# A change to a kernel

A Trainium2 kernel in raw Bass. Each change is traced through the code before it is run; then its result is given, and at the end why.

## The inputs

From the reference program:

~~~python
D_MODEL = 1024
BATCH = 1
SEQ = 128
DEPTH = 1
DEC_BATCH = 1
DEC_SEQ = 1024
PAST_LEN = 256
GRID_W = 64
D_MIX = D_MODEL
POOL_W = D_MIX // 2
POOL_WINDOWS = (2, 4, 8, 16)
N_POOL_GROUPS = 4
POOL_GROUP_DIM = POOL_W // N_POOL_GROUPS
MLSTM_W = D_MIX - POOL_W
MLSTM_HEADS = 4
MLSTM_HEAD_DIM = MLSTM_W // MLSTM_HEADS
QK_CONV_W = 3
CHUNK = 64
D_FF = 2816
N_GATE_COLS = 4 * MLSTM_HEADS
IN_COLS = POOL_W + 4 * MLSTM_W + N_GATE_COLS
ALPHA = (2.0 * DEPTH) ** 0.25
BETA = (8.0 * DEPTH) ** -0.25
LN_EPS = 1e-5
kernel_name = 'hybrid_pool_mlstm_diffusion_step'
_drawn_inputs = setup_inputs
def setup_inputs(seed: int = 0) -> dict:
    key = jax.random.key(seed)
    ks = jax.random.split(key, 26)
    f32 = jnp.float32
    def nrm(k, shape, s):
        return jax.random.normal(k, shape, f32) * s
    H, DH = MLSTM_HEADS, MLSTM_HEAD_DIM
    gate_base = jnp.array([0.0, 3.0, 0.0, 3.0], f32)[None, :, None]
    return {
        'x_prompt': nrm(ks[0], (BATCH, SEQ, D_MODEL), 1.0),
        'x_sample': nrm(ks[1], (DEC_BATCH, DEC_SEQ, D_MODEL), 1.0),
        'c': nrm(ks[2], (DEC_BATCH, D_MODEL), 1.0),
        'state_C': nrm(ks[3], (DEC_BATCH, DEPTH, 2, H, DH, DH), DH ** -0.5),
        'state_n': nrm(ks[4], (DEC_BATCH, DEPTH, 2, H, DH), 0.5),
        'state_m': nrm(ks[5], (DEC_BATCH, DEPTH, 2, H), 1.0),
        'c_ctx': nrm(ks[6], (D_MODEL,), 1.0),
        'w_ada': nrm(ks[7], (DEPTH, D_MODEL, 6 * D_MODEL), D_MODEL ** -0.5),
        'b_ada': nrm(ks[8], (DEPTH, 6 * D_MODEL), 0.02),
        'w_in': nrm(ks[9], (DEPTH, D_MODEL, IN_COLS), D_MODEL ** -0.5),
        'b_gates': (gate_base + nrm(ks[10], (DEPTH, 4, H), 0.5)).reshape(DEPTH, N_GATE_COLS),
        'w_qk_conv': nrm(ks[11], (DEPTH, QK_CONV_W, 2 * MLSTM_W), QK_CONV_W ** -0.5),
        'hn_g': 1.0 + nrm(ks[12], (DEPTH, MLSTM_W), 0.05),
        'w_pool': nrm(ks[13], (DEPTH, N_POOL_GROUPS, POOL_GROUP_DIM, POOL_GROUP_DIM), POOL_GROUP_DIM ** -0.5),
        'pool_scale': 1.0 + nrm(ks[14], (DEPTH, POOL_W), 0.05),
        'w_out': nrm(ks[15], (DEPTH, D_MIX, D_MODEL), BETA * D_MIX ** -0.5),
        'ln1_g': 1.0 + nrm(ks[16], (DEPTH, D_MODEL), 0.05),
        'ln1_b': nrm(ks[17], (DEPTH, D_MODEL), 0.02),
        'w_up': nrm(ks[18], (DEPTH, D_MODEL, 2 * D_FF), D_MODEL ** -0.5),
        'w_dw': nrm(ks[19], (DEPTH, 3, 3, D_FF), 1.0 / 3.0),
        'b_dw': nrm(ks[20], (DEPTH, D_FF), 0.02),
        'w_down': nrm(ks[21], (DEPTH, D_FF, D_MODEL), BETA * D_FF ** -0.5),
        'ln2_g': 1.0 + nrm(ks[22], (DEPTH, D_MODEL), 0.05),
        'ln2_b': nrm(ks[23], (DEPTH, D_MODEL), 0.02),
    }
def setup_inputs(seed=0):
    import zlib
    import numpy as np
    out = dict(_drawn_inputs(seed))
    spreads = {}
    factors = {'state_C': 8.0,
     'state_n': 8.0,
     'state_m': 8.0,
     'hn_g': 8.0,
     'pool_scale': 4.685,
     'ln1_b': 2.748,
     'b_dw': 8.0,
     'ln2_b': 2.913}
    for name, (base, spread) in spreads.items():
        noise = np.random.default_rng([zlib.crc32(name.encode()), seed]).standard_normal(out[name].shape)
        drawn = base * np.exp(spread * noise) if base else spread * noise
        out[name] = __import__('jax').numpy.asarray(drawn.astype(out[name].dtype))
    for name, factor in factors.items():
        out[name] = (out[name] * factor).astype(out[name].dtype)
    return out
~~~

## The kernel

This version passes the check below. Parts that the changes do not touch are left out, as marked.

~~~python
import concourse.bass as bass
from concourse import mybir
import numpy as np
from contextlib import ExitStack
F32 = mybir.dt.float32
F32R = mybir.dt.float32r
ALU = mybir.AluOpType
ACT = mybir.ActivationFunctionType
P = 128
DM = 1024
KT = DM // P
LAT, CTX = 1024, 128
T = LAT + CTX
NT = T // P
LT = NT - 1
GN = 384
NG = T // GN
GT = GN // P
# ... lines 19 to 21 left out
FF = 2816
FT = FF // P
NGATE = 16
ALPHA = 2.0 ** 0.25
EPS = 1e-5
QK_SCALE = float(P) ** -0.5
UC = 512
RAWN = 4
NPROJ = 16
N_ACT_TAP = 6
U_LO = 28
U_C = 2 * NPROJ
U_OUT = U_C + 2 * H
# ... lines 35 to 40 stand in the diff
N_ADA1 = 2 * DM // AC
N_ADA = 6 * DM // AC
ADA1_RING = 6
ADA_AT = 2 * 6 * KT
NTAP = 9
# ... lines 46 to 57 left out
def layer(nc, x_prompt, x_sample, c, state_C, state_n, state_m, c_ctx, w_ada, b_ada, w_in, b_gates,
          w_qk_conv, hn_g, w_pool, pool_scale, w_out, ln1_g, ln1_b, w_up, w_dw, b_dw, w_down,
          ln2_g, ln2_b, inv_count, y_prompt, y_sample, new_C, new_n, new_m, scan_rows, gate_rows, pool_out, x1_rows):
    with ExitStack() as stack, nc.allow_non_contiguous_dma(reason="normaliser column of the state, stabiliser rows"):
        def sem(name):
            return stack.enter_context(nc.semaphore(name))
        top = [(nc.sbuf_base + 63) // 64 * 64]
        def place(name, shape, at=None, dt=F32):
            size = 4 * int(np.prod(shape[1:]))
            if at is None:
                at = top[0]
                top[0] = (at + size + 31) // 32 * 32
            return nc.alloc_sbuf_tensor_at(name, shape, dt, offset=(at + 31) // 32 * 32)
        raw = place("raw", [P, RAWN, UC])
        whi = place("whi", [P, 2, UC], dt=F32R)
        wlo = place("wlo", [P, 2, UC], dt=F32R)
# ... lines 74 to 78 left out
        neghalf = place("neghalf", [P, H, 1])
        one11 = place("one11", [P, 1])
        pick = place("pick", [P, 2, 2])
        stats = place("stats", [P, 4, 12])
        mv = place("mv", [P, 4, 2])
        rstd = place("rstd", [P, 4, 1])
# ... lines 85 to 117 left out
        top[0] = work_at + 16 * T
        cs_at = top[0]
        Cs = place("Cs", [P, 2, H, P + 1])
        tok = place("tok", [P, 3, P])
# ... lines 122 to 138 left out
        top[0] = tmp_at
# ... lines 140 to 149 left out
        top[0] = M0 + 2 * big
# ... lines 151 to 156 left out
        grows = place("grows", [P, 2, DM], top[0] - 4 * T)
        acc = place("acc", [P, T])
        hm2_at = top[0]
        hm2 = place("hm2", [P, KT, P])
        top[0] = hm2_at
        ushi = place("ushi", [P, 2, GN], dt=F32R)
        uslo = place("uslo", [P, 2, GN], dt=F32R)
        assert top[0] <= nc.sbuf_usable_end, (top[0], nc.sbuf_usable_end)
        u = place("u", [P, FT, T], M0)
        top[0] = M0 + 4 * FT * T
        zt = place("zt", [P, 4, DM])
# ... lines 168 to 174 stand in the diff
        dve_chain, act_chain, pool_chain = sem("dve_chain"), sem("act_chain"), sem("pool_chain")
        rows_in, rowsd_in, bg_in, wg_in = sem("rows_in"), sem("rowsd_in"), sem("bg_in"), sem("wg_in")
        inv_in, m0_in, wpl_in, cs_in = sem("inv_in"), sem("m0_in"), sem("wpl_in"), sem("cs_in")
# ... lines 178 to 185 left out
        var_ready, rstd_ready, xn_ready, pe_xT = sem("var_ready"), sem("rstd_ready"), sem("xn_ready"), sem("pe_xT")
# ... lines 187 to 195 left out
        both = range(2)
# ... lines 197 to 199 left out
        pe_s, p_ready, pe_kt, kw_ready = ([sem(f"{n}{d}") for d in both] for n in ("pe_s", "p_ready", "pe_kt", "kw_ready"))
        pe_num, num_used, pe_u, u_used = ([sem(f"{n}{d}") for d in both] for n in ("pe_num", "num_used", "pe_u", "u_used"))
# ... lines 202 to 205 left out
        mixhi_ready, mixlo_ready = sem("mixhi_ready"), sem("mixlo_ready")
        pe_grows, growT_ready, gate_out, grows_in, ln_in = (sem("pe_grows"), sem("growT_ready"), sem("gate_out"),
            sem("grows_in"), sem("ln_in"))
# ... lines 209 to 221 stand in the diff
            count = [0]
            def link(ins):
                count[0] += 1
                ins.then_inc(semaphore, 1)
                engine.wait_ge(semaphore, count[0])
            return link
        def x_rows(x_s, x_p, t):
            return x_s[0, t * P:(t + 1) * P, :] if t < LT else x_p[0, :, :]
        def who(t):
            return int(t >= LT)
        def bc(ap, shape):
            return ap.to_broadcast(shape)
        def times(b):
            return len(range(b, NT, 4))
        def grp(g):
            return slice(g * GN, (g + 1) * GN)
# ... lines 238 to 246 left out
        N_GM = NT - 2
        def out_bank(g, i):
            return (2 * GT * g + i) % 8
        def down_bank(g, i):
            return (2 * GT * g + i + 6) % 8
        def lo_ready(n):
            pool_mix, pool_up, dve_down = U_OUT - U_LO, (U_OUT + U_UP) // 2 - U_LO, (U_UP - U_OUT) // 2 + U_LO
            if n < U_LO:
                return wlo_dve, n + 1
            if n < U_OUT:
                return wlo_pool, n - U_LO + 1
            if n < U_UP:
# ... lines 259 to 266 stand in the diff
            if n >= RAWN:
                wait_lo(eng, n - RAWN)
        def h_bank(ck):
            return 5 if ck < LT else 7
        def raw_wait(eng, n):
            eng.wait_ge(raw_in[n % RAWN], 16 * (n // RAWN + 1))
# ... lines 273 to 275 left out
        def _(sp):
# ... lines 277 to 387 left out
            def load_out(n):
                wait_raw_free(sp, n)
                j = n - U_OUT
                k, half = (j // 2) % KT, j % 2
# ... lines 392 to 399 left out
            def load_x(t):
                if t >= 4:
                    sp.wait_ge(y_out[t % 4], 16 * (t // 4))
                    sp.wait_ge(tb_ready, t - 3)
                sp.dma_start(yt[:, t % 4, :], x_rows(x_sample, x_prompt, t)).then_inc(y_in[t % 4], 16)
# ... lines 405 to 414 stand in the diff
                    for d in both:
                        sp.wait_ge(pe_kt[d], NSTEP)
                        sp.wait_ge(pe_s[d], NSTEP)
                    row, vector = ((0, ln1_g), (1, ln1_b))[n - U_OUT - 5]
                    sp.dma_start(lnrows[:, row, :], vector[0].partition_broadcast(P)).then_inc(ln_in, 16)
                if n == U_OUT + 8:
# ... lines 421 to 427 stand in the diff
                    load_x(n - U_OUT - 12)
                if g >= 1:
# ... lines 430 to 443 left out
            def load_up(i, col):
                for q in range(4):
                    if i is None:
                        wait_raw_free(sp, U_UP + q)
                    else:
                        free, count = lo_ready(U_UP + q)
                        sp.wait_ge(free, 4 * i + (count - RAWN))
                    unit = up_v[:, (q % 2) * KT // 2:(q % 2 + 1) * KT // 2, bass.ds(col + (FF if q < 2 else 0), P)]
                    sp.dma_start(raw[:, q, :].rearrange("p (k n) -> p k n", k=KT // 2), unit).then_inc(raw_in[q], 16)
            load_up(None, 0)
            for t in range(NT - GT, NT):
# ... lines 455 to 504 stand in the diff
            mm = nc.tensor.matmul
            pe.wait_ge(ident_ready, 2)
# ... lines 507 to 822 left out
            def up_tile(i, first=False):
                for q in range(2 if first else 0, 4):
                    ready, count = lo_ready(U_UP + q)
                    pe.wait_ge(ready, 4 * i + count)
                    if q == 0:
                        pe.wait_ge(g_out, i)
                    if q == 2:
                        if first:
                            pe.wait_ge(g_out, 1)
                            pe.wait_ge(hm2_act, NT)
                        else:
                            pe.wait_ge(u_ready, i)
                    for g in range(NG):
                        for k in range(KT // 2):
                            kk = (q % 2) * KT // 2 + k
                            for a, b in ((whi, h2hi), (whi, h2lo), (wlo, h2hi)):
                                last = mm(ps[:, 3 * (q // 2) + g, 0:GN], a[:, q % 2, k * P:(k + 1) * P], b[:, kk, grp(g)],
                                          start=(kk == 0 and a is whi and b is h2hi), stop=(kk == KT - 1 and a is wlo))
                    last.then_inc(pe_unit, 1)
            pe.wait_ge(out_used, 2 * NT)
# ... lines 843 to 875 stand in the diff
            fn = nc.scalar.activation
            def hi(n):
                raw_wait(act, n)
                if n >= 2:
                    act.wait_ge(pe_unit, n - 1)
                fn(whi[:, n % 2, :], raw[:, n % RAWN, :], ACT.Copy).then_inc(whi_ready, 1)
            act.wait_ge(rows_in, 7 * 16)
            fn(rowsv[0:V_BADA, :], rowsv[0:V_BADA, :], ACT.Silu).then_inc(rows_silu, 1)
            act.wait_ge(pe_rows, 1)
            fn(colv[:, :], ps[:, 7, 0:NV], ACT.Copy).then_inc(cols_ready, 1)
            half = NTAP * FT // 2
# ... lines 887 to 1029 left out
            def up_tile(i, first=False, last_tile=False):
                for q in range(4):
                    m = q + 2
                    act.wait_ge(raw_in[m % 4], 16 * i + 16 * (U_UP // 4 + 1 + m // 4))
                    act.wait_ge(pe_unit, 4 * i + (U_UP + q + 1))
                    fn(whi[:, m % 2, :], raw[:, m % 4, :], ACT.Copy).then_inc(whi_ready, 1)
                    if q == 1:
                        g0 = 4 if first else 0
                        if not first:
                            act.wait_ge(conv_ready, i)
                        fn(gs[:, :].rearrange("p (g n) -> p g n", g=NG), ps[:, g0:g0 + 3, 0:GN], ACT.Copy).then_inc(g_out, 1)
                if not last_tile:
                    gelu(i)
            def gelu(i):
                act.wait_ge(conv_ready, 1 * i + 1)
                fn(acc[:, :], acc[:, :], ACT.Gelu_apprx_tanh, bias=taps[:, NTAP:NTAP + 1]).then_inc(gelu_ready, 1)
            up_tile(0, first=True)
# ... lines 1047 to 1076 stand in the diff
            nc.gpsimd.memset(ident[:, :], 0.0).then_inc(ident_ready, 1)
            pool.wait_ge(ident_ready, 1)
            nc.gpsimd.affine_select(out=ident[:, :], in_=ident[:, :], compare_op=ALU.not_equal, fill=1.0, base=0,
                                    pattern=[[-1, P]], channel_multiplier=1).then_inc(ident_ready, 1)
            def sub_hi(out, full, hi_part):
                return nc.gpsimd.tensor_tensor(out, full, hi_part.bitcast(F32), ALU.subtract)
# ... lines 1083 to 1092 left out
            tt = nc.gpsimd.tensor_tensor
# ... lines 1094 to 1143 left out
            def lo(n):
                pool.wait_ge(whi_ready, n + 1)
                sub_hi(wlo[:, n % 2, :], raw[:, n % RAWN, :], whi[:, n % 2, :]).then_inc(wlo_pool, 1)
# ... lines 1147 to 1168 left out
            for s in range(NSTEP):
# ... lines 1170 to 1179 left out
                for _ in range(n_fin):
                    pool.wait_ge(hvar_ready, fin + 1)
                    tt(rsh[:, fin % 2, :, :], mvh[:, fin % 2, :, 1:2], neghalf[:, :, :], ALU.pow).then_inc(hrstd_ready, 1)
# ... lines 1183 to 1186 left out
            pool.wait_ge(hvar_ready, fin + 1)
            tt(rsh[:, fin % 2, :, :], mvh[:, fin % 2, :, 1:2], neghalf[:, :, :], ALU.pow).then_inc(hrstd_ready, 1)
            def mix_lo(g):
# ... lines 1190 to 1197 stand in the diff
                sub_hi(h2lo[:, :, chunk(t)], hm2[:, :, :], h2hi[:, :, chunk(t)]).then_inc(h2lo_ready, 1)
            def gain_mult(buf, t, rows, count):
                pool.wait_ge(lnorm, count)
                tt(buf[:, t % 4, :], buf[:, t % 4, :], rows[:, 0, :], ALU.mult).then_inc(g_mult, 1)
            def gain_add(buf, t, rows, count, done):
                pool.wait_ge(g_mult, count)
                tt(buf[:, t % 4, :], buf[:, t % 4, :], rows[:, 1, :], ALU.add).then_inc(done, 1)
            for g in range(NG):
                if g == 1:
                    pool.wait_ge(ln_in, 32)
                j0, t0 = 2 * GT * (g - 1), GT * (g - 1)
# ... lines 1209 to 1225 left out
            j0, a, b = 2 * GT * (NG - 1), NT - 3, NT - 2
# ... lines 1227 to 1236 left out
            def up_tile(i):
                for q in range(4):
                    m = q + 2
                    pool.wait_ge(whi_ready, 4 * i + (U_UP + m + 1))
                    sub_hi(wlo[:, m % 2, :], raw[:, m % 4, :], whi[:, m % 2, :]).then_inc(wlo_pool, 1)
            with pool.Fori(0, FT - 1) as i:
# ... lines 1243 to 1290 stand in the diff
            v = nc.vector
            tt, tsc, stt = v.tensor_tensor, v.tensor_scalar, v.scalar_tensor_tensor
# ... lines 1293 to 1297 left out
            v.memset(neghalf[:, :, :], -0.5).then_inc(consts_ready, 1)
            def norm_stats(buf, slot, count, ready, load, load_count):
                dve.wait_ge(load, load_count)
                for b in range(2):
                    ins = v.bn_stats(stats[:, slot, 6 * b:6 * b + 6], buf[:, b * 512:(b + 1) * 512])
# ... lines 1303 to 1305 left out
            def normalise(out, buf, slot, ready, count):
                dve.wait_ge(ready, count)
                return tsc(out, buf, mv[:, slot, 0:1], rstd[:, slot, :], ALU.subtract, ALU.mult)
# ... lines 1309 to 1329 left out
            def lo(n):
                dve.wait_ge(whi_ready, n + 1)
                tt(wlo[:, n % 2, :], raw[:, n % RAWN, :], whi[:, n % 2, :].bitcast(F32), ALU.subtract).then_inc(wlo_dve, 1)
# ... lines 1333 to 1592 left out
            def residual(t, buf, tmp, rows, out_sem, out_count, used, before):
                g, i = t // GT, t % GT
                dve.wait_ge(y_in[t % 4], 16 * (t // 4 + 1 + before * times(t % 4)))
                for half in range(2):
                    dve.wait_ge(out_sem, out_count(g, i, half))
                    cols = slice(half * 512, (half + 1) * 512)
                    tt(tmp[:, cols], ps[:, (down_bank if before else out_bank)(g, 2 * i + half), :], rows[:, who(t), cols], ALU.mult).then_inc(used, 1)
                dve.wait_ge(used, 2 * (t + 1))
                link(stt(buf[:, t % 4, :], buf[:, t % 4, :], ALPHA, tmp[:, :], ALU.mult, ALU.add))
            def ln_stats(buf):
                slot = nst[0] % 4
                for b in range(2):
# ... lines 1605 to 1614 stand in the diff
                    dve.wait_ge(pe_yT, t // GT * GT)
                residual(t, yt, tb, grows, pe_unit, lambda g, i, half: U_OUT + (g + 1) * KT * 2, out_used, 0)
            def norm1(t):
                ln_norm(yt[:, t % 4, :], yt[:, t % 4, :], 2 * GT * (t // GT) + t % GT).then_inc(lnorm, 1)
            def stats2(t):
                dve.wait_ge(x1_ready, t + 1)
# ... lines 1621 to 1628 left out
            def gain_both(buf, t, rows, count, done):
                dve.wait_ge(lnorm, count)
                link(tt(buf[:, t % 4, :], buf[:, t % 4, :], rows[:, 0, :], ALU.mult))
                tt(buf[:, t % 4, :], buf[:, t % 4, :], rows[:, 1, :], ALU.add).then_inc(done, 1)
            for g in range(NG):
                if g == 1:
                    dve.wait_ge(grows_in, 32)
                a, b, c_ = (GT * (g - 1) + i for i in range(GT))
# ... lines 1637 to 1662 left out
            a, b, c_ = range(NT - GT, NT)
            dve.wait_ge(ln_in, 32)
            j0 = 2 * GT * (NG - 1)
# ... lines 1666 to 1687 left out
            norm_second(c_, 5)
            dve.wait_ge(h2lo_ready, c_)
            h2_lo(c_)
            lat3 = [x[:, 0:LAT].rearrange("p (r w) -> p r w", w=GRID_W) for x in (gs, acc)]
            others = [(dy, dx) for dx in (-1, 0, 1) for dy in (-1, 0, 1) if (dy, dx) != (0, 0)]
# ... lines 1693 to 1699 stand in the diff
                dve.wait_ge(g_out, i + 1)
                v.tensor_copy(taps[:, 0:NTAP], dwc[:, :].rearrange("p (t f) -> p t f", f=FT)[:, :, bass.ds(i, 1)])
                step(v.tensor_copy(taps[:, NTAP:NTAP + 1], colv[:, bass.ds(i + V_BDW, 1)]), 1)
                step(tsc(acc[:, :], gs[:, :], taps[:, 4:5], None, ALU.mult), 2)
                for m, (dy, dx) in enumerate(others):
# ... lines 1705 to 1708 left out
                for dx in (-1, 1):
                    co, ci = shifted(CTX, dx)
                    ins = stt(acc[:, LAT:T][:, co], gs[:, LAT:T][:, ci], taps[:, 4 + dx:5 + dx], acc[:, LAT:T][:, co],
                              ALU.mult, ALU.add)
                    if dx < 0:
# ... lines 1714 to 1721 stand in the diff
                   acc[:, :].rearrange("p (g n) -> p g n", g=NG), ps[:, 3:6, 0:GN], ALU.mult).then_inc(u_ready, 1)
            up_tile(0)
            for b in range(4):
# ... lines 1725 to 1776 stand in the diff
_OUTS = [(1, CTX, DM), (1, LAT, DM), (1, 1, 2, H, P, P), (1, 1, 2, H, P), (1, 1, 2, H)]
def inverse_counts():
# ... lines 1779 to 1794 left out
    args.append(nc.dram_tensor("gate_rows", (2, 2 * KT, P), F32).ap())
    args.append(nc.dram_tensor("pool_out", (2, P, H, T), F32).ap())
    args.append(nc.dram_tensor("x1_rows", (NT, P, DM), F32).ap())
# ... lines 1798 to 1800 left out
~~~

## The check

Each version is built for the chip and then run in the instruction-level simulator with its race detector on. The run must end, and the outputs must be finite and agree with the reference within bounds. A version can fail by a data race, a semaphore race, a deadlock, NaN or inf, wrong values, a read of memory that it has not written, or a refusal by the build. The simulator fills memory that was never written with NaN and refuses most reads of bytes that still belong to an earlier tile. The race detector takes semaphore waits and drains, with what follows from them, as order. Queue order serves between TensorE's matmuls and transposes, except in the row-tile case below; on another engine it does not order a compute instruction's write after an earlier compute instruction's read, whatever the distance. It also counts as data races, when nothing orders them, two engines on one PSUM bank and 32-partition quadrant, reads included; two matmuls from different row tiles of one tiling mode into one bank and quadrant; and two Pool instructions in which different Q7 cores both read or both write the same 16 partitions, the cores being counted from each operand's start partition. A wait on an engine's compute instruction covers its earlier compute instructions. Most reads of SBUF or PSUM bytes last written under another tensor's name are refused, padding included.

## Change 1, to the kernel above

~~~diff
--- before.py
+++ after.py
@@ -35,6 +35,9 @@
 U_UP = U_OUT + NG * KT * 2
 U_DOWN = U_UP + FT * 4
 U_END = U_DOWN + NG * FT * 2
+GU = 2 * FT
+DRING = 8
+USRING = 4
 V_C, V_CC, V_BADA, V_HN, V_PS, V_CONV, V_BDW, NV = 0, 8, 16, 64, 68, 72, 96, 118
 A_SH1, A_SC1, A_G1, A_SH2, A_SC2, A_G2 = (KT * i for i in range(6))
 AC = 256
@@ -168,7 +171,17 @@
         zb = place("zb", [P, DM])
         grows2 = place("grows2", [P, 2, DM])
         lnrows2 = place("lnrows2", [P, 2, DM])
-        assert top[0] <= hm2_at
+        dhi = place("dhi", [P, DRING - 2, UC], dt=F32R)
+        dlo = place("dlo", [P, DRING - 2, UC], dt=F32R)
+        ushi2 = place("ushi2", [P, 2, GN], dt=F32R)
+        uslo2 = place("uslo2", [P, 2, GN], dt=F32R)
+        assert top[0] <= hm2_at - 8 * T
+        def dslot(n):
+            slot = (n - U_DOWN) % DRING
+            return (whi[:, slot, :], wlo[:, slot, :]) if slot < 2 else (dhi[:, slot - 2, :], dlo[:, slot - 2, :])
+        def uslot(kt):
+            slot = kt % USRING
+            return (ushi[:, slot, :], uslo[:, slot, :]) if slot < 2 else (ushi2[:, slot - 2, :], uslo2[:, slot - 2, :])
         ps = stack.enter_context(nc.psum_tensor("ps", [P, 8, 512], F32))
         raw_in = [sem(f"raw_in{b}") for b in range(RAWN)]
         whi_ready, wlo_dve, wlo_pool, pe_unit = sem("whi_ready"), sem("wlo_dve"), sem("wlo_pool"), sem("pe_unit")
@@ -209,13 +222,13 @@
         y_in = [sem(f"y_in{b}") for b in range(4)]
         pe_out, out_used, t_added = sem("pe_out"), sem("out_used"), sem("t_added")
         g_mult = sem("g_mult")
-        lvar, lrstd, lnorm, x1_ready = sem("lvar"), sem("lrstd"), sem("lnorm"), sem("x1_ready")
+        lnorm, x1_ready = sem("lnorm"), sem("x1_ready")
         y_out = [sem(f"y_out{b}") for b in range(4)]
         tb_ready, pe_yT, hm2_act, h2hi_ready, h2lo_ready = (sem("tb_ready"), sem("pe_yT"), sem("hm2_act"),
             sem("h2hi_ready"), sem("h2lo_ready"))
         g_out, conv_step, conv_ready, gelu_ready, u_ready = (sem("g_out"), sem("conv_step"), sem("conv_ready"),
             sem("gelu_ready"), sem("u_ready"))
-        ushi_ready, uslo_ready = sem("ushi_ready"), sem("uslo_ready")
+        ushi_ready, uslo_ready, uslo_first, pe_zt = sem("ushi_ready"), sem("uslo_ready"), sem("uslo_first"), sem("pe_zt")
         ln2_in = sem("ln2_in")
         down_used, z_ready = sem("down_used"), sem("z_ready")
         def chain(engine, semaphore):
@@ -259,8 +272,13 @@
                 return (wlo_pool, pool_mix + (n - U_OUT) // 2 + 1) if n % 2 else (wlo_dve, U_LO + (n - U_OUT) // 2 + 1)
             if n < U_DOWN:
                 return wlo_pool, pool_up + n - U_UP + 1
-            return (wlo_pool, pool_up + U_DOWN - U_UP + (n - U_DOWN) // 2 + 1) if n % 2 else (
-                wlo_dve, dve_down + (n - U_DOWN) // 2 + 1)
+            return (wlo_pool, pool_up + n - U_UP + 1) if n < U_DOWN + 4 else (wlo_dve, dve_down + n - U_DOWN - 3)
+        def ulo_ready(kt):
+            return (uslo_first, kt + 1) if kt < USRING else (uslo_ready, kt - USRING + 1)
+        def load_gate_rows(eng, dst, g, done):
+            for w in range(2):
+                eng.dma_start(dst[:, w, :].rearrange("p (k f) -> p k f", f=P), gate_rows[g, w::2, :].partition_broadcast(P)
+                              ).then_inc(done, 16)
         def wait_lo(eng, n):
             eng.wait_ge(*lo_ready(n))
         def wait_raw_free(eng, n):
@@ -405,10 +423,6 @@
             def store_x1(t):
                 sp.wait_ge(x1_ready, t + 1)
                 sp.dma_start(x1_rows[t], yt[:, t % 4, :]).then_inc(y_out[t % 4], 16)
-            def load_gate_rows(dst, g, done):
-                for w in both:
-                    sp.dma_start(dst[:, w, :].rearrange("p (k f) -> p k f", f=P), gate_rows[g, w::2, :].partition_broadcast(P)
-                                 ).then_inc(done, 16)
             for n in range(U_OUT + RAWN, U_UP):
                 g, r = divmod(n - U_OUT, 2 * KT)
                 if n in (U_OUT + 5, U_OUT + 6):
@@ -421,7 +435,7 @@
                     for d in both:
                         sp.wait_ge(pe_u[d], 2 * NSTEP - 2)
                     sp.wait_ge(gate_out, 16)
-                    load_gate_rows(grows, 0, grows_in)
+                    load_gate_rows(sp, grows, 0, grows_in)
                 if n == U_OUT + 12:
                     sp.wait_ge(mixlo_ready, NG)
                 if U_OUT + 12 <= n < U_OUT + 12 + GT:
@@ -455,50 +469,51 @@
                 store_x1(t)
             with sp.Fori(0, FT - 1) as before:
                 load_up(before + 1, P * before + P)
-            first_pair = 0
-            def load_down(g, pair):
-                rows2 = [bass.ds(pair * 2 * P + b * P, P) for b in both]
-                for q in range(4):
-                    unit = w_down[0, rows2[q // 2], (q % 2) * UC:(q % 2 + 1) * UC]
-                    if g == 0 and pair is first_pair:
-                        wait_raw_free(sp, U_DOWN + q)
-                    else:
-                        free, count = lo_ready(U_DOWN + g * 2 * FT + q)
-                        sp.wait_ge(free, 2 * pair + (count - RAWN // 2))
-                    sp.dma_start(raw[:, q, :], unit).then_inc(raw_in[q], 16)
-            load_down(0, 0)
-            sp.wait_ge(pe_unit, U_DOWN)
-            load_gate_rows(grows2, 1, grows_in)
-            sp.dma_start(lnrows2[:, 0, :], ln2_g[0].partition_broadcast(P)).then_inc(ln2_in, 16)
-            sp.dma_start(lnrows2[:, 1, :], ln2_b[0].partition_broadcast(P)).then_inc(ln2_in, 16)
-            for b in range(4):
-                sp.wait_ge(y_out[b], 16 * times(b))
-            for t in range(GT):
+            def load_down(q, row, free, count):
+                sp.wait_ge(free, count)
+                sp.dma_start(raw[:, q, :], w_down[0, bass.ds(row, P), (q % 2) * UC:(q % 2 + 1) * UC]).then_inc(raw_in[q], 16)
+            def load_z(t):
+                sp.wait_ge(y_out[t % 4], 16 * (t // 4 + times(t % 4)))
                 sp.dma_start(zt[:, t % 4, :], x1_rows[t]).then_inc(y_in[t % 4], 16)
             def store_y(t):
                 sp.wait_ge(z_ready, t + 1)
                 sp.dma_start(x_rows(y_sample, y_prompt, t), zt[:, t % 4, :]).then_inc(y_out[t % 4], 16)
             for g in range(NG):
-                if g > 0:
-                    load_down(g, 0)
-                with sp.Fori(1, 9) as pair:
-                    load_down(g, pair)
-                if g > 0:
-                    for i in range(GT - 1):
-                        store_y((g - 1) * GT + i)
-                    for i in range(GT):
-                        t = g * GT + i
-                        if t >= 4:
-                            sp.wait_ge(y_out[t % 4], 16 * (t // 4 + times(t % 4)))
-                        sp.dma_start(zt[:, t % 4, :], x1_rows[t]).then_inc(y_in[t % 4], 16)
-                with sp.Fori(9, FT // 2) as pair:
-                    load_down(g, pair)
-                if g > 0:
-                    store_y(g * GT - 1)
-            for i in range(GT):
-                store_y((NG - 1) * GT + i)
+                peeled = 8 if g == 0 else 0
+                for r in range(peeled):
+                    load_down(r % 4, r // 2 * P, *lo_ready(U_DOWN + r - RAWN))
+                for first, last in ((2, 4), (4, 6), (6, 8), (8, FT // 2)) if g == 0 else ((0, 5), (5, 6), (6, 8), (8, FT // 2)):
+                    with sp.Fori(first, last) as pair:
+                        for q in range(4):
+                            free, count = lo_ready(U_DOWN + g * GU + 8 + q)
+                            load_down(q, pair * (2 * P) + q // 2 * P, free, 4 * pair + (count - 8 - RAWN))
+                    if g == 0:
+                        if last == 4:
+                            load_gate_rows(sp, grows2, 1, grows_in)
+                        if last == 6:
+                            for row, vector in enumerate((ln2_g, ln2_b)):
+                                sp.dma_start(lnrows2[:, row, :], vector[0].partition_broadcast(P)).then_inc(ln2_in, 16)
+                        if last == 8:
+                            for t in range(4):
+                                load_z(t)
+                    else:
+                        if last == 5:
+                            store_y(g * GT - 3)
+                            store_y(g * GT - 2)
+                        if last == 6:
+                            store_y(g * GT - 1)
+                        if last == 8:
+                            for t in range(4, 4 + GT) if g == 1 else range(4 + GT, NT):
+                                load_z(t)
+            for t in range(NT - GT, NT - 1):
+                store_y(t)
+            for half in range(2):
+                cols = slice(half * DM // 2, (half + 1) * DM // 2)
+                sp.wait_ge(z_ready, NT + half)
+                sp.dma_start(x_rows(y_sample, y_prompt, NT - 1)[:, cols], zt[:, (NT - 1) % 4, cols]
+                             ).then_inc(y_out[(NT - 1) % 4], 16)
             for b in range(4):
-                sp.wait_ge(y_out[b], 16 * 2 * times(b))
+                sp.wait_ge(y_out[b], 16 * (2 * times(b) + (b == (NT - 1) % 4)))
             sp.wait_ge(state_out, 96)
         @block.tensor
         def _(pe):
@@ -843,33 +858,77 @@
             up_tile(0, first=True)
             with pe.Fori(1, FT) as i:
                 up_tile(i)
-            def down_pair(g, pair, first=False, final_pair=False):
-                for q in range(4):
-                    ready, count = lo_ready(U_DOWN + g * 2 * FT + q)
-                    pe.wait_ge(ready, 2 * pair + count)
-                    if q % 2 == 0:
-                        pe.wait_ge(uslo_ready, 2 * pair + (g * FT + q // 2 + 1))
+            def down_mms(g, i, q_bank, kt_slot, n_slot, start, stop):
+                hi_w, lo_w = dslot(n_slot)
+                hi_u, lo_u = uslot(kt_slot)
+                tok = slice(i * P, (i + 1) * P)
+                out = ps[:, down_bank(g, 2 * i + q_bank), :]
+                mm(out, hi_u[:, tok], hi_w, start=start, stop=False)
+                mm(out, hi_u[:, tok], lo_w, start=False, stop=False)
+                return mm(out, lo_u[:, tok], hi_w, start=False, stop=stop)
+            for g in range(NG):
+                n0, kt0 = U_DOWN + g * GU, g * FT
+                if g == 0:
                     for i in range(GT):
-                        bank = down_bank(g, 2 * i + q % 2)
-                        if first and q < 2:
-                            if g >= 1:
-                                before = 2 * GT * g + 2 * i + q % 2 - 8
-                                if before >= 0:
-                                    pe.wait_ge(down_used, before + 1)
-                            elif bank == 3:
-                                pe.wait_ge(u_ready, FT)
-                            elif bank == 0:
-                                pe.wait_ge(g_out, FT)
-                        for a, b in ((ushi, whi), (ushi, wlo), (uslo, whi)):
-                            last = mm(ps[:, bank, :], a[:, q // 2, i * P:(i + 1) * P], b[:, q % 2, :],
-                                      start=(first and q < 2 and a is ushi and b is whi),
-                                      stop=(final_pair and q >= 2 and a is uslo))
-                    last.then_inc(pe_unit, 1)
-            for g in range(NG):
-                down_pair(g, 0, first=True)
-                with pe.Fori(1, FT // 2 - 1) as pair:
-                    down_pair(g, pair)
-                down_pair(g, FT // 2 - 1, final_pair=True)
+                        if i == 1:
+                            pe.wait_ge(g_out, FT)
+                        if i == 2:
+                            pe.wait_ge(u_ready, FT)
+                        for r in range(4):
+                            if i == 0:
+                                pe.wait_ge(*lo_ready(n0 + r))
+                                if r % 2 == 0:
+                                    pe.wait_ge(*ulo_ready(kt0 + r // 2))
+                            last = down_mms(g, i, r % 2, kt0 + r // 2, n0 + r, r < 2, False)
+                            if i == GT - 1:
+                                last.then_inc(pe_unit, 1)
+                else:
+                    for r in range(4):
+                        pe.wait_ge(*lo_ready(n0 + r))
+                        if r % 2 == 0:
+                            pe.wait_ge(*ulo_ready(kt0 + r // 2))
+                        for i in range(GT):
+                            if r < 2 and GT * g + i >= 4:
+                                pe.wait_ge(down_used, GT * g + i - 3)
+                            last = down_mms(g, i, r % 2, kt0 + r // 2, n0 + r, r < 2, False)
+                        last.then_inc(pe_unit, 1)
+                def double(step):
+                    for j in range(8):
+                        r = 4 + j
+                        ready, count = lo_ready(n0 + 12 + j)
+                        pe.wait_ge(ready, 8 * step + (count - 8))
+                        if j % 2 == 0:
+                            ready, count = ulo_ready(kt0 + 6 + j // 2)
+                            pe.wait_ge(ready, 4 * step + (count - 4))
+                        for i in range(GT):
+                            last = down_mms(g, i, r % 2, kt0 + r // 2, n0 + r, False, False)
+                        last.then_inc(pe_unit, 1)
+                if g == 0:
+                    for j in range(8):
+                        r = 4 + j
+                        pe.wait_ge(*lo_ready(n0 + r))
+                        if j % 2 == 0:
+                            pe.wait_ge(*ulo_ready(kt0 + r // 2))
+                        for i in range(GT):
+                            last = down_mms(g, i, r % 2, kt0 + r // 2, n0 + r, False, False)
+                        last.then_inc(pe_unit, 1)
+                with pe.Fori(1 if g == 0 else 0, 4) as step:
+                    double(step)
+                for i in range(GT):
+                    very_last = g == NG - 1 and i == GT - 1
+                    rs = range(GU - 8, GU)
+                    for r in sorted(rs, key=lambda r: r % 2) if very_last else rs:
+                        if i == 0:
+                            pe.wait_ge(*lo_ready(n0 + r))
+                            if r % 2 == 0:
+                                pe.wait_ge(*ulo_ready(kt0 + r // 2))
+                        last = down_mms(g, i, r % 2, kt0 + r // 2, n0 + r, False, r >= GU - 2)
+                        if very_last and r >= GU - 2:
+                            last.then_inc(pe_zt, 1)
+                        elif i == GT - 1 and not very_last:
+                            last.then_inc(pe_unit, 1)
+                    if i < GT - 1:
+                        last.then_inc(pe_zt, 1)
         @block.scalar
         def _(act):
             link = chain(act, act_chain)
@@ -1047,30 +1106,36 @@
             with act.Fori(1, FT - 1) as i:
                 up_tile(i)
             up_tile(FT - 1, last_tile=True)
-            def down_pair(g, pair, last_pair=False):
-                base = U_DOWN + g * 2 * FT
-                for q in range(4):
-                    if not (last_pair and g == NG - 1 and q >= 2):
-                        m = q + 2
-                        act.wait_ge(raw_in[m % 4], 16 * pair + 16 * (base // 4 + 1 + m // 4))
-                        act.wait_ge(pe_unit, 4 * pair + (base + q + 1))
-                        fn(whi[:, m % 2, :], raw[:, m % 4, :], ACT.Copy).then_inc(whi_ready, 1)
-                    if q % 2 == 1:
-                        if last_pair:
-                            if g < NG - 1:
-                                fn(ushi[:, q // 2, :], u[:, q // 2, grp(g + 1)], ACT.Copy).then_inc(ushi_ready, 1)
-                        else:
-                            fn(ushi[:, q // 2, :], u[:, bass.ds(2 * pair + (2 + q // 2), 1), grp(g)], ACT.Copy
-                               ).then_inc(ushi_ready, 1)
+            def down_hi(n, m):
+                act.wait_ge(raw_in[m], 16 * (n // RAWN + 1))
+                act.wait_ge(pe_unit, max(U_DOWN, n - DRING + 1))
+                fn(dslot(n)[0], raw[:, m, :], ACT.Copy).then_inc(whi_ready, 1)
+            def us_hi(g, kt, slot):
+                fn(uslot(slot)[0], u[:, kt, grp(g)], ACT.Copy).then_inc(ushi_ready, 1)
             for b in range(2):
-                fn(ushi[:, b, :], u[:, b, grp(0)], ACT.Copy).then_inc(ushi_ready, 1)
+                us_hi(0, b, b)
+            down_hi(U_DOWN + 2, 2)
+            down_hi(U_DOWN + 3, 3)
+            us_hi(0, 2, 2)
+            us_hi(0, 3, 3)
             gelu(FT - 1)
+            for r in range(4, 8):
+                down_hi(U_DOWN + r, r % 4)
             act.wait_ge(u_ready, FT)
             for g in range(NG):
-                down_pair(g, 0)
-                with act.Fori(1, FT // 2 - 1) as pair:
-                    down_pair(g, pair)
-                down_pair(g, FT // 2 - 1, last_pair=True)
+                n0, kt0 = U_DOWN + g * GU, g * FT
+                for r in range(8, 12) if g == 0 else range(4):
+                    down_hi(n0 + r, r % 4)
+                    if r % 2:
+                        us_hi(g, r // 2, kt0 + r // 2)
+                with act.Fori(1 if g == 0 else 0, 5) as step:
+                    for j in range(8):
+                        r = 4 + j
+                        act.wait_ge(raw_in[r % 4], 32 * step + 16 * ((n0 + r) // 4 + 1))
+                        act.wait_ge(pe_unit, 8 * step + (n0 + r - DRING + 1))
+                        fn(dslot(n0 + r)[0], raw[:, r % 4, :], ACT.Copy).then_inc(whi_ready, 1)
+                        if r % 2:
+                            fn(uslot(kt0 + r // 2)[0], u[:, bass.ds(4 * step + r // 2, 1), grp(g)], ACT.Copy).then_inc(ushi_ready, 1)
         @block.gpsimd
         def _(pool):
             link = chain(pool, pool_chain)
@@ -1190,8 +1255,8 @@
                 pool.wait_ge(mixhi_ready, g + 1)
                 sub_hi(mixlo[:, H:2 * H, grp(g)], qk[:, 0:H, grp(g)], mixhi[:, H:2 * H, grp(g)]).then_inc(mixlo_ready, 1)
             def rstd_ln(j):
-                pool.wait_ge(lvar, j + 1)
-                tt(rstd[:, j % 4, :], mv[:, j % 4, 1:2], neghalf[:, 0, :], ALU.pow).then_inc(lrstd, 1)
+                pool.wait_ge(var_ready, NT + j + 1)
+                tt(rstd[:, j % 4, :], mv[:, j % 4, 1:2], neghalf[:, 0, :], ALU.pow).then_inc(rstd_ready, 1)
             def h2_lo(t):
                 pool.wait_ge(h2hi_ready, t + 1)
                 pool.wait_ge(h2lo_ready, t)
@@ -1243,48 +1308,24 @@
                 up_tile(i)
             lo(U_DOWN - 2)
             lo(U_DOWN - 1)
-            lo(U_DOWN + 1)
-            def down_pair(g, pair, last_pair=False):
-                base = U_DOWN + g * 2 * FT
-                for q in (1, 3):
-                    if not (last_pair and g == NG - 1 and q >= 2):
-                        m = q + 2
-                        pool.wait_ge(whi_ready, 4 * pair + (base + m + 1))
-                        sub_hi(wlo[:, m % 2, :], raw[:, m % 4, :], whi[:, m % 2, :]).then_inc(wlo_pool, 1)
-                    if not (last_pair and g == NG - 1):
-                        pool.wait_ge(ushi_ready, 2 * pair + (g * FT + 2 + q // 2 + 1))
-                        src = u[:, q // 2, grp(g + 1)] if last_pair else u[:, bass.ds(2 * pair + (2 + q // 2), 1), grp(g)]
-                        sub_hi(uslo[:, q // 2, :], src, ushi[:, q // 2, :]).then_inc(uslo_ready, 1)
-            for b in range(2):
-                pool.wait_ge(ushi_ready, b + 1)
-                sub_hi(uslo[:, b, :], u[:, b, grp(0)], ushi[:, b, :]).then_inc(uslo_ready, 1)
-            for g in range(NG):
-                down_pair(g, 0)
-                down_pair(g, 1)
-                if g >= 1:
-                    for i in range(GT):
-                        rstd_ln(2 * NT + (g - 1) * GT + i)
-                down_pair(g, 2)
-                if g == 0:
-                    pool.wait_ge(ln2_in, 32)
-                    with pool.Fori(3, 9) as pair:
-                        down_pair(g, pair)
-                else:
-                    for i in range(GT):
-                        t = (g - 1) * GT + i
-                        down_pair(g, 3 + 2 * i)
-                        gain_mult(zt, t, lnrows2, NT + t + 1)
-                        down_pair(g, 4 + 2 * i)
-                        gain_add(zt, t, lnrows2, N_GM + t + 1, z_ready)
-                with pool.Fori(9, FT // 2 - 1) as pair:
-                    down_pair(g, pair)
-                down_pair(g, FT // 2 - 1, last_pair=True)
-            j0, a = 2 * NT + (NG - 1) * GT, NT - 3
-            rstd_ln(j0)
-            gain_mult(zt, a, lnrows2, NT + a + 1)
-            rstd_ln(j0 + 1)
-            gain_add(zt, a, lnrows2, N_GM + a + 1, z_ready)
-            rstd_ln(j0 + 2)
+            def down_lo(n, m):
+                pool.wait_ge(whi_ready, n + 1)
+                hi_w, lo_w = dslot(n)
+                sub_hi(lo_w, raw[:, m, :], hi_w).then_inc(wlo_pool, 1)
+            def us_lo(kt):
+                pool.wait_ge(ushi_ready, kt + 1)
+                hi_u, lo_u = uslot(kt)
+                sub_hi(lo_u, u[:, kt, grp(0)], hi_u).then_inc(uslo_first, 1)
+            down_lo(U_DOWN, 0)
+            down_lo(U_DOWN + 1, 1)
+            us_lo(0)
+            us_lo(1)
+            down_lo(U_DOWN + 2, 2)
+            down_lo(U_DOWN + 3, 3)
+            us_lo(2)
+            us_lo(3)
+            for t in range(NT):
+                rstd_ln(2 * NT + t)
         @block.vector
         def _(dve):
             link = chain(dve, dve_chain)
@@ -1605,10 +1646,10 @@
                     ins = v.bn_stats(stats[:, slot, 6 * b:6 * b + 6], buf[:, b * 512:(b + 1) * 512])
                 link(ins)
                 link(v.bn_aggr(mv[:, slot, :], stats[:, slot, :]))
-                tsc(mv[:, slot, 1:2], mv[:, slot, 1:2], EPS, None, ALU.add).then_inc(lvar, 1)
+                tsc(mv[:, slot, 1:2], mv[:, slot, 1:2], EPS, None, ALU.add).then_inc(var_ready, 1)
                 nst[0] += 1
             def ln_norm(out, buf, j):
-                return normalise(out, buf, j % 4, lrstd, j + 1)
+                return normalise(out, buf, j % 4, rstd_ready, NT + j + 1)
             dve.wait_ge(ada_b, 1)
             def res1(t):
                 if t >= 1:
@@ -1693,7 +1734,7 @@
             n_conv = len(others) + 3
             def shifted(n, d):
                 return slice(max(0, -d), n - max(0, d)), slice(max(0, d), n - max(0, -d))
-            def up_tile(i, last_tile=False):
+            def up_tile(i):
                 def step(ins, m):
                     ins.then_inc(conv_step, 1)
                     dve.wait_ge(conv_step, n_conv * i + m)
@@ -1714,8 +1755,6 @@
                         step(ins, n_conv)
                     else:
                         ins.then_inc(conv_ready, 1)
-                if last_tile:
-                    lo(U_DOWN)
                 dve.wait_ge(gelu_ready, i + 1)
                 dve.wait_ge(pe_unit, 4 * i + (U_UP + 4))
                 tt(u[:, bass.ds(i, 1), :].rearrange("p a (g n) -> p (a g) n", g=NG),
@@ -1725,52 +1764,91 @@
                 dve.wait_ge(y_out[b], 16 * times(b))
             with dve.Fori(1, FT - 1) as i:
                 up_tile(i)
-            up_tile(FT - 1, last_tile=True)
-            def res2(t):
-                residual(t, zt, zb, grows2, pe_unit, lambda g, i, half: U_DOWN + (g + 1) * 2 * FT - 1 + half, down_used, 1)
-            def norm3(t):
-                ln_norm(zt[:, t % 4, :], zt[:, t % 4, :], 2 * NT + t).then_inc(lnorm, 1)
-            def down_pair(g, pair, last_pair=False):
-                base = U_DOWN + g * 2 * FT
-                for m in (2, 4):
-                    if not (last_pair and g == NG - 1 and m >= 4):
-                        dve.wait_ge(whi_ready, 4 * pair + (base + m + 1))
-                        tt(wlo[:, m % 2, :], raw[:, m % 4, :], whi[:, m % 2, :].bitcast(F32), ALU.subtract).then_inc(wlo_dve, 1)
+            up_tile(FT - 1)
+            def res2(t, halves=1):
+                bank, wide = down_bank(t // GT, 2 * (t % GT)), DM // halves
+                dve.wait_ge(y_in[t % 4], 16 * (t // 4 + 1 + times(t % 4)))
+                for half in range(halves):
+                    g, i = t // GT, t % GT
+                    if i < GT - 1:
+                        dve.wait_ge(pe_zt, (GT - 1) * g + i + 1)
+                    elif g < NG - 1:
+                        dve.wait_ge(pe_unit, U_DOWN + (g + 1) * GU)
+                    else:
+                        dve.wait_ge(pe_zt, (GT - 1) * NG + half + 1)
+                    cols = slice(half * wide, (half + 1) * wide)
+                    src = ps[:, bank + half:bank + half + 2 // halves, :].rearrange("p a n -> p (a n)")
+                    tt(zb[:, cols], src, grows2[:, who(t), cols], ALU.mult).then_inc(down_used, 1)
+                    dve.wait_ge(down_used, t + 1 + half)
+                    link(stt(zt[:, t % 4, cols], zt[:, t % 4, cols], ALPHA, zb[:, cols], ALU.mult, ALU.add))
+                    if halves == 2:
+                        v.bn_stats(stats[:, t % 4, 6 * half:6 * half + 6], zt[:, t % 4, cols])
+            def stats3(t):
+                ln_stats(zt[:, t % 4, :])
+            def gain3(t, halves=1):
+                slot, wide = (2 * NT + t) % 4, DM // halves
+                dve.wait_ge(rstd_ready, 3 * NT + t + 1)
+                for half in range(halves):
+                    z = zt[:, t % 4, half * wide:(half + 1) * wide]
+                    cols = slice(half * wide, (half + 1) * wide)
+                    link(stt(z, z, mv[:, slot, 0:1], lnrows2[:, 0, cols], ALU.subtract, ALU.mult))
+                    stt(z, z, rstd[:, slot, :], lnrows2[:, 1, cols], ALU.mult, ALU.add).then_inc(z_ready, 1)
+            def down_lo(n, m, count):
+                dve.wait_ge(whi_ready, count)
+                hi_w, lo_w = dslot(n)
+                tt(lo_w, raw[:, m, :], hi_w.bitcast(F32), ALU.subtract).then_inc(wlo_dve, 1)
+            def us_lo(slot, src, count):
+                dve.wait_ge(ushi_ready, count)
+                hi_u, lo_u = uslot(slot)
+                tt(lo_u, src, hi_u.bitcast(F32), ALU.subtract).then_inc(uslo_ready, 1)
+            def lo_pair(g, kt):
+                for r in (2 * kt, 2 * kt + 1):
+                    n = U_DOWN + g * GU + r
+                    down_lo(n, r % 4, n + 1)
+                if g or kt >= USRING:
+                    us_lo(g * FT + kt, u[:, kt, grp(g)], g * FT + kt + 1)
             for g in range(NG):
-                tiles = range((g - 1) * GT, g * GT)
+                a, b, c_ = range((g - 1) * GT, g * GT) if g else (0, 0, 0)
                 if g == 1:
                     dve.wait_ge(ln2_in, 32)
                     dve.wait_ge(grows_in, 64)
-                if g >= 1:
-                    res2(tiles[0])
-                    res2(tiles[1])
-                down_pair(g, 0)
-                if g >= 1:
-                    res2(tiles[2])
-                down_pair(g, 1)
-                if g >= 1:
-                    for t in tiles:
-                        ln_stats(zt[:, t % 4, :])
-                down_pair(g, 2)
-                if g >= 1:
-                    for t in tiles:
-                        norm3(t)
-                with dve.Fori(3, FT // 2 - 1) as pair:
-                    down_pair(g, pair)
-                down_pair(g, FT // 2 - 1, last_pair=True)
+                if g:
+                    for step, arg in ((res2, a), (stats3, a), (res2, b)):
+                        step(arg)
+                    lo_pair(g, 0)
+                    stats3(b)
+                    lo_pair(g, 1)
+                    gain3(a)
+                    res2(c_)
+                    lo_pair(g, 2)
+                    stats3(c_)
+                    lo_pair(g, 3)
+                    gain3(b)
+                    lo_pair(g, 4)
+                    lo_pair(g, 5)
+                    gain3(c_)
+                else:
+                    for kt in range(2, 6):
+                        lo_pair(g, kt)
+                with dve.Fori(1, 5) as step:
+                    for j in range(8):
+                        r = 4 + j
+                        n, kt = U_DOWN + g * GU + r, g * FT + r // 2
+                        down_lo(n, r % 4, 8 * step + (n + 1))
+                        if r % 2:
+                            us_lo(kt, u[:, bass.ds(4 * step + r // 2, 1), grp(g)].rearrange("p a n -> p (a n)"),
+                                  4 * step + (kt + 1))
             a, b, c_ = range(NT - GT, NT)
             res2(a)
-            ln_stats(zt[:, a % 4, :])
+            stats3(a)
             res2(b)
-            norm3(a)
-            ln_stats(zt[:, b % 4, :])
-            res2(c_)
-            norm3(b)
-            ln_stats(zt[:, c_ % 4, :])
-            dve.wait_ge(z_ready, b)
-            gain_both(zt, b, lnrows2, NT + b + 1, z_ready)
-            norm3(c_)
-            gain_both(zt, c_, lnrows2, NT + c_ + 1, z_ready)
+            stats3(b)
+            gain3(a)
+            gain3(b)
+            res2(c_, halves=2)
+            link(v.bn_aggr(mv[:, (2 * NT + c_) % 4, :], stats[:, c_ % 4, :]))
+            tsc(mv[:, (2 * NT + c_) % 4, 1:2], mv[:, (2 * NT + c_) % 4, 1:2], EPS, None, ALU.add).then_inc(var_ready, 1)
+            gain3(c_, halves=2)
 _INS = ["x_prompt", "x_sample", "c", "state_C", "state_n", "state_m", "c_ctx", "w_ada", "b_ada", "w_in", "b_gates",
         "w_qk_conv", "hn_g", "w_pool", "pool_scale", "w_out", "ln1_g", "ln1_b", "w_up", "w_dw", "b_dw", "w_down",
         "ln2_g", "ln2_b"]
~~~

### Trace

1. Hunks in order.
 - Constants: GU=44, DRING=8, USRING=4.
 - Places: adds `dhi`, `dlo` (12288 B each) and `ushi2`, `uslo2` (3072 B each), with `dslot`, `uslot` and a tighter assert.
 - Semaphores: drops `lvar` and `lrstd`; adds `uslo_first` and `pe_zt`.
 - `lo_ready` is remapped for down units, and `ulo_ready` is new.
 - SP: down loads, `load_z` and stores rewritten; the last store is split in halves.
 - PE: down phase rewritten over the ring, with `pe_zt` for early tiles.
 - ACT: `down_hi`, `us_hi`. Pool: first four `lo` units, four `us_lo`, then all `rstd_ln`.
 - DVE: remaining `lo` work, `res2` (two banks per read, or halves), `stats3`, `gain3`, and a hand-written end for tile 8.

2. Unit numbers: U_OUT=40, U_UP=88, U_DOWN=176, n0=176, 220, 264. In `lo_ready`, pool_up=36 gives `wlo_pool` 125..128 for units 176..179; dve_down=52 gives `wlo_dve` 53 for unit 180. Pool issues exactly `down_lo` 176..179 after units 174 and 175. DVE no longer runs `lo(U_DOWN)`, and its first down unit is 180 (`lo_pair(0, 2)`). The counts agree.

3. ACT order: `up_tile(FT-1)` ends with units 176, 177; then 178, 179, 180..183, 184..187 and the loop from 188. For g=1 it runs 220..223, then 224 onward. `raw_in` for unit 176 is 16*45, which matches n//4+1. Loop: `32 * step + 16 * ((n0 + r) // 4 + 1)` adds two loads per slot per step, matching eight units on four slots.

4. Can a ring slot be overwritten while PE reads it? `down_hi` waits `max(U_DOWN, n - DRING + 1)`, so unit n-8 is finished. The u slot for kt is written after the odd unit 2kt+1 of its group, whose wait covers unit 2kt-7, the last reader of kt-4. At g=1, unit 221 waits pe_unit 214, so unit 213 (kt 18, slot 2) is done, and kt 22 takes slot 2. The lo halves follow the hi halves through `whi_ready` and `ushi_ready`.

5. Do the new buffers lie over operands of the up phase? The places between are left out. The first writes to `dhi` and `ushi2` follow `pe_unit >= 176`, so every up matmul is over; the assert stops them 8*T bytes below `hm2_at`. `acc` is the 4*T bytes just below `hm2_at`; the place of `gs` is left out. The removed `sp.wait_ge(pe_unit, U_DOWN)` before `grows2` is replaced: pair 2 waits `wlo_dve` 53, which follows `whi_ready` 181, which follows `pe_unit` 176.

6. PE counts: g=0 has 4+8+24+8=44 units, g=1 has 4+32+8=44. `double` waits for unit n0+4+8*step+j, and kt0+2+4*step+j//2, both exact. The tail needs units n0+36..43 together; unit n0+43 needs only pe_unit n0+36, already reached. No circular wait appears.

7. Banks: g=0 uses 6,7 / 0,1 / 2,3. `g_out` FT precedes 0,1 and `u_ready` FT precedes 2,3. Tile t reuses the pair of t-4 and waits `down_used` t-3. For t=4 that is 1 and for t=5 it is 2, both from `res2` calls that DVE makes before `lo_pair(1, 0)`; t=8 needs 5, from `res2(4)` before `lo_pair(2, 0)`. Every DVE pair starts at an even bank of at most 6, so `bank + 2` stays inside eight.

8. `pe_zt`: 1,2 / 3,4 / 5,6, then 7 and 8 for the two halves of the last tile. Sorting by r%2 finishes even r first, with 42 giving 7. DVE reads half 0's bank while PE writes the other bank, so there is no collision.

9. SP: `load_z(4)` waits y_out[0] 16*4, meaning three x1 stores and `store_y(0)`, issued earlier. Loads 7 and 8 follow stores 3 and 4. The final wait on y_out[0] is 16*7: three x1 rows, two whole tiles and two halves. The half stores wait z_ready 9 and 10, matching `gain3(c_, halves=2)`.

10. Merged `var_ready`/`rstd_ready` counts assume NT earlier increments; those lines are left out. Slots: j=2*NT+t uses (18+t)%4 in `ln_stats`, `rstd_ln` and `gain3` alike.

11. DVE same-engine dependencies. `res2`: `tt(zb...)` increments `down_used` and a wait follows before `stt` reads zb; `stt` is linked. In `ln_stats` the second `bn_stats` goes through `link(ins)` before `bn_aggr`. Does the hand-written end for tile 8 keep that? In `res2(c_, halves=2)` the statement is `v.bn_stats(stats[:, t % 4, 6 * half:6 * half + 6], zt[:, t % 4, cols])`, with no `then_inc` and no wait.

12. Half 0 writes stats slot 0, columns 0..5; half 1's `down_used` 10 wait then covers it. Half 1 writes columns 6..11 as the final instruction of `res2`. The next DVE instruction is `link(v.bn_aggr(mv[:, (2 * NT + c_) % 4, :], stats[:, c_ % 4, :]))`, which reads slot 0, all twelve columns. `link` receives an already issued instruction; its wait comes after `bn_aggr`, not before. Nothing orders the write of columns 6..11 before this read.

13. Does the DVE queue supply that order? The Trainium skill's Vector engine page says the drain does not make a same-engine read-after-write safe, and reports stale reads of a small statistic by the next instruction. The stated check also grants queue order only to TensorE. The conflict therefore stands, on every schedule.

14. Remainder of the end: `tsc` follows the linked `bn_aggr`, Pool waits `var_ready`, and `gain3` waits `rstd_ready` 3*NT+9 and links its first `stt`. These close.

15. Weighing: ring reuse, banks, counts and the store order close. The remaining certain fault is the unordered `bn_stats` to `bn_aggr` pair on `stats` for tile 8, which a race detector should report, before any numerical effect is judged. The forecast is a data race in SBUF.

Verdict before the run: it fails with a data race (chance of passing: 6 in 100).

### Result

The version failed with a data race.

~~~text
RaceCondition: Single-core race (core 0)
READ(stats_60) without proper synchronization with prior op WRITE(stats_60) which is DVE instruction #1594, but this READ is only synchronized with DVE instructions through #1593.
Prior Instruction I-9753 : DVE BNStats wait:S[dve_chain]>=375 out=[dt.float32@stats_60_set+6:[[48, 128], [1, 6]]] in=[dt.float32@zt_133_set+512:[[4096, 128], [1, 512]]] 
Current Instruction I-9754 : DVE BNStatsAggregate out=[dt.float32@mv_61_set+4:[[8, 128], [1, 2]]] in=[dt.float32@stats_60_set:[[48, 128], [1, 12]]]  update:S[dve_chain]++1
~~~

## Trying a fix

Step 12 found this fault. I-9753 is the half 1 `v.bn_stats` on `stats_60_set+6`, DVE #1594. I-9754, `bn_aggr`, reads all twelve columns, synchronized only through #1593. The repair must place a completion wait or a drain between them, and `link` around `bn_stats` supplies the wait.

~~~diff
--- before.py
+++ after.py
@@ -1783,5 +1783,5 @@
                     link(stt(zt[:, t % 4, cols], zt[:, t % 4, cols], ALPHA, zb[:, cols], ALU.mult, ALU.add))
                     if halves == 2:
-                        v.bn_stats(stats[:, t % 4, 6 * half:6 * half + 6], zt[:, t % 4, cols])
+                        link(v.bn_stats(stats[:, t % 4, 6 * half:6 * half + 6], zt[:, t % 4, cols]))
             def stats3(t):
                 ln_stats(zt[:, t % 4, :])
~~~

Each half's `bn_stats` now increments `dve_chain` and DVE waits for it, so `bn_aggr` starts after columns 6..11 are written. The two extra counts come from straight-line calls outside the loops, and `link` numbers its later waits itself. No memory is added. The remaining risk is a fault in the last `tsc`, `rstd_ln` or `gain3` that the first report hid, or wrong values; the printed counts and slots there agree. Chance of passing: 88 in 100.

The patched version passed the check.

The run confirms the cure in the simulator; the patched version was not run on a chip. The `link` for half 1 is the order that was missing. The one for half 0 is more than needed, since half 1's `down_used` wait of 10 already covers that write; it holds the half 1 multiply until the half 0 statistics are complete. The split end for tile 8 is kept, and the printed lines show no other place to mend.

## Why change 1 failed

The rule that decides the case is that a DVE read of bytes that an earlier DVE instruction wrote needs a completion wait or a drain between the two. The Trainium skill's Vector engine page agrees, with stale reads measured on trn2, so a chip could read stale statistics; this exact pair was not run there. Before the change tile 8 went through `ln_stats`, whose `link(ins)` stands before `bn_aggr`.

The trace in hindsight. The forecast was right, and steps 11 to 13 decided it. The message also fits the remark in step 12 that half 0 was already covered.

Recounted and found right: `wlo_pool` 125..128, `wlo_dve` 53, 16*45 for unit 176, 44 units per group on PE, `pe_zt` 7 and 8, and 16*7 on the last store wait.

Step 10 rested on left-out lines for the earlier `var_ready` counts, and step 5 on the unseen place of `gs`. The patched version differs only in the one `link` around `bn_stats`, which is traced once for each half, and passes, so the simulator found no fault in those places or in the ring, the banks and the stores.

To carry over. When a change replaces a shared helper by a hand-split copy, on VectorE or on another engine where queue order does not serve, check that each write and each later read of the same bytes in the copy still have a completion wait or a drain between them, as the helper's `link(ins)` gave between `bn_stats` and `bn_aggr`.
